# A change to a kernel

A Trainium2 kernel in Tile. Each change is traced through the code before it is run; then its result is given, and at the end why.

## The inputs

From the reference program:

~~~python
D_MODEL = 1024
BATCH = 1
SEQ = 256
DEPTH = 2
DEC_BATCH = 8
DEC_SEQ = 16
PAST_LEN = 128
CHUNK = 64
N_EVEN = (DEPTH + 1) // 2
N_ODD = DEPTH // 2
SC_WIDTH = D_MODEL // 2
SC_CONV = 3
FOX_HEADS = 8
HEAD_DIM = 64
FOX_WIDTH = FOX_HEADS * HEAD_DIM
Q_BLOCK = 128
EVEN_IN = 3 * SC_WIDTH + 3 * FOX_WIDTH + FOX_HEADS
FORGET_BIAS_INIT = 3.0
D_INNER = 2 * D_MODEL
SSM_HEAD_DIM = 64
SSM_HEADS = D_INNER // SSM_HEAD_DIM
SSM_GROUPS = 4
D_STATE = 128
SSM_CONV = 4
CONV_DIM = D_INNER + 2 * SSM_GROUPS * D_STATE
ODD_IN = D_INNER + CONV_DIM + SSM_HEADS
D_FF = 2816
FFN_CONV = 3
EPS = 1e-6
RESID_SCALE = (2 * DEPTH) ** -0.5
kernel_name = 'hybrid_stream_shortconv_fox_ssd_convffn'
~~~

The reference program's inputs, by name, type and shape:

~~~text
x_prompt: float32 [1, 256, 1024]
x_sample: float32 [8, 16, 1024]
cache_fox_k: float32 [1, 8, 128, 8, 64]
cache_fox_v: float32 [1, 8, 128, 8, 64]
cache_fox_logf: float32 [1, 8, 128, 8]
state_sconv: float32 [1, 8, 2, 512]
state_ssm_conv: float32 [1, 8, 3, 3072]
state_ssm: float32 [1, 8, 32, 64, 128]
state_ffn_conv: float32 [2, 8, 2, 2816]
norm_mix: float32 [2, 1024]
norm_ffn: float32 [2, 1024]
w_in_even: float32 [1, 1024, 3080]
conv_a_w: float32 [1, 3, 512]
q_norm: float32 [1, 64]
k_norm: float32 [1, 64]
b_forget: float32 [1, 8]
w_out_even: float32 [1, 1024, 1024]
w_in_odd: float32 [1, 1024, 5152]
ssm_conv_w: float32 [1, 4, 3072]
ssm_conv_b: float32 [1, 3072]
dt_bias: float32 [1, 32]
a_log: float32 [1, 32]
d_skip: float32 [1, 32]
ssm_norm: float32 [1, 2048]
w_out_odd: float32 [1, 2048, 1024]
w_up: float32 [2, 1024, 5632]
ffn_conv_w: float32 [2, 3, 2816]
ffn_conv_b: float32 [2, 2816]
w_down: float32 [2, 2816, 1024]
~~~

## The kernel

This version passes the check below. Parts that the changes do not touch are left out, as marked.

~~~python
from contextlib import ExitStack
import numpy as np
import concourse.bacc as bacc
import concourse.bass as bass
import concourse.tile as tile
from concourse import mybir
from concourse.bass_utils import run_bass_kernel_spmd
F32 = mybir.dt.float32
F32R = mybir.dt.float32r
I32 = mybir.dt.int32
AF = mybir.ActivationFunctionType
ALU = mybir.AluOpType
AX = mybir.AxisListType
PSUM = bass.MemoryType.PSUM
P = 128
NT = 384
KT = 8
NB, LB = 8, 16
NF = 22
EPS = 1e-6
NEG = -1.0e30
WC = 1024
FILL_E = 0.0
FILL_O = (1.4, 1.7, 1.7, 0.7)
RC = 1024
_COLS = [("g_mix", 16), ("g_ffn", 16), ("cva", 12), ("cvf", 132), ("cvfb", 44),
         ("cvs", 96), ("cvsb", 24), ("qg", 1), ("kg", 1), ("sng", 16), ("bf", 8), ("dtb", 32), ("alog", 32), ("dsk", 32)]
COL, NPRM = {}, 0
for _n, _w in _COLS:
    COL[_n] = NPRM
    NPRM += _w
_CST = [("ident", 128), ("T", 128), ("Ts", 128), ("U", 128), ("Us", 128), ("Tj", 16),
        ("caus", 128), ("smask", 16), ("bmask", 8), ("bmask4", 4), ("nid8", 8), ("nidS", 128), ("ones", 256)]
CCOL, NCST = {}, 0
for _n, _w in _CST:
    CCOL[_n] = (NCST, _w)
    NCST += _w
def _constants():
    c = np.zeros((P, NCST), np.float32)
    i = np.arange(P)
    k, q = i[:, None], i[None, :]
    same = (k // LB) == (q // LB)
    def put(name, a):
        o, w = CCOL[name]
        c[: a.shape[0], o:o + w] = a
# ... lines 46 to 49 left out
    put("Us", (k > q) & same)
    put("Tj", (i % LB)[:, None] <= np.arange(LB)[None, :])
    put("caus", np.where(q > k, NEG, 0.0))
    put("smask", np.where(np.arange(LB)[None, :] > (i % LB)[:, None], NEG, 0.0))
    put("bmask", (i // LB)[:, None] == np.arange(NB)[None, :])
    put("bmask4", ((i % 64) // LB)[:, None] == np.arange(4)[None, :])
    j8 = np.arange(8)
    h64 = np.full((P, 1), -1)
    h64[0:8, 0], h64[32:40, 0] = j8, j8
    put("nid8", np.where(h64 == j8[None, :], -1.0, 0.0))
    put("nidS", np.where(h64 == q // LB, -1.0, 0.0))
    put("ones", np.ones((P, 256)))
    return c
def _cols(v):
    return np.asarray(v).reshape(-1, P).T
def _pack(x):
# ... lines 66 to 69 left out
    blocks = []
    def fm(w, cols, kts=None):
        n = w.shape[0] // P
        for c in cols:
            for kt in (range(n) if kts is None else kts):
                blocks.append(w[kt * P:(kt + 1) * P, c:c + P])
    def tm(w, c):
        for kt in range(w.shape[0] // P):
            blocks.append(w[kt * P:(kt + 1) * P, c:c + 512])
# ... lines 79 to 86 left out
    def ffn(layer):
        wu, wd = x["w_up"][layer], x["w_down"][layer]
        for j in range(NF):
            fm(wu, (P * j, P * (NF + j)))
        fm(wd, range(0, 1024, P))
    ffn(0)
    wi, wo = x["w_in_odd"][0], x["w_out_odd"][0]
    def chan(g):
        fm(wi, (4096 + P * g, 4608 + P * g))
        fm(wi, range(2048 + 512 * g, 2560 + 512 * g, P))
    def out(g):
        for c in (0, 512):
            for kt in range(4 * g, 4 * g + 4):
                blocks.append(wo[kt * P:(kt + 1) * P, c:c + 512])
# ... lines 101 to 109 left out
    w = np.concatenate(blocks, 1)
    a["w"] = w.reshape(P, -1, RC).transpose(1, 0, 2)
    def small(w):
        return w.reshape(KT, P, -1).transpose(1, 0, 2).reshape(P, -1)
    a["wsm"] = np.concatenate([small(x["w_in_even"][0][:, 3072:]), small(x["w_in_odd"][0][:, 5120:])], 1)
    prm = np.zeros((P, NPRM), np.float32)
    def put(name, arr, off=0):
        o = COL[name] + off
        prm[:, o:o + arr.shape[1]] = arr
# ... lines 119 to 130 left out
    put("qg", np.tile(x["q_norm"][0], 2)[:, None])
    put("kg", np.tile(x["k_norm"][0], 2)[:, None])
    def row(v):
        return np.broadcast_to(np.asarray(v)[None, :], (P, len(v)))
    put("bf", row(x["b_forget"][0]))
    put("dtb", row(x["dt_bias"][0]))
# ... lines 137 to 140 left out
    a["krow"] = row(np.tile(x["k_norm"][0], 8))
    def state(s, n):
        b, t, f = s.shape
        return s.transpose(2, 0, 1).reshape(n, P, b, t).transpose(1, 0, 2, 3)
    a["st_sc"] = state(x["state_sconv"][0], 4)
    a["st_ssm"] = state(x["state_ssm_conv"][0], 24)
    a["st_ffn"] = np.stack([state(x["state_ffn_conv"][l], NF) for l in range(2)])
    ck = x["cache_fox_k"][0].reshape(NB, P, 4, P)
    a["kc"] = ck.transpose(0, 3, 2, 1)
    a["vc"] = x["cache_fox_v"][0].reshape(NB, P, 512)
    a["lfc"] = x["cache_fox_logf"][0].transpose(2, 0, 1)
    a["h0"] = x["state_ssm"][0].reshape(NB, 4, 512, P).transpose(0, 1, 3, 2)
    return {k: np.ascontiguousarray(v) for k, v in a.items()}
_OUT = {
# ... lines 155 to 158 left out
def _unpack(r):
    tok = r["o_y"].reshape(1024, NT).T
    y_p, y_s = tok[:256].reshape(1, 256, 1024), tok[256:].reshape(NB, LB, 1024)
    def split(t, n):
        t = t.reshape(NT, 8, n)
        return t[:256].reshape(1, 1, 256, 8, n), t[256:].reshape(1, NB, LB, 8, n)
# ... lines 165 to 168 left out
    def conv(t, w):
        f = t.transpose(1, 0, 2).reshape(-1, 9 * w)
        return f[:, :w].T[None], f[:, w:].reshape(-1, NB, w).transpose(1, 2, 0)
    psc, ssc = conv(r["o_sc"], 2)
    psm, ssm = conv(r["o_sm"], 3)
    pf, sf = zip(*[conv(r["o_ff"][l], 2) for l in range(2)])
    hp = r["o_hp"].transpose(0, 2, 1).reshape(1, 1, 32, 64, P)
    hs = r["o_hs"].transpose(0, 1, 3, 2).reshape(1, NB, 32, 64, P)
    out = (y_p, y_s, pk, pv, plf, psc[None], psm[None], hp, np.stack(pf),
           sk, sv, slf, ssc[None], ssm[None], hs, np.stack(sf))
    return tuple(np.ascontiguousarray(o) for o in out)
def build(nc, tc, d, stop=None):
    ctx = ExitStack()
    V, S, G, T = nc.vector, nc.scalar, nc.gpsimd, nc.tensor
    cp = ctx.enter_context(tc.tile_pool(name="cp", bufs=1))
    wraw = ctx.enter_context(tc.tile_pool(name="wraw", bufs=3))
    wsp = ctx.enter_context(tc.tile_pool(name="wsp", bufs=3))
    tiny = ctx.enter_context(tc.tile_pool(name="tiny", bufs=2))
    mm = ctx.enter_context(tc.tile_pool(name="mm", bufs=4, space=PSUM))
    aux = ctx.enter_context(tc.tile_pool(name="aux", bufs=4, space=PSUM))
    def pmm(name):
        return mm.tile([P, 512], F32, tag="mm", name=name)
    def paux(name):
        return aux.tile([P, 512], F32, tag="aux", name=name)
    X = cp.tile([P, KT, NT], F32, name="X")
    prm = cp.tile([P, NPRM], F32, name="prm")
    cst = cp.tile([P, NCST], F32, name="cst")
    nc.sync.dma_start(out=prm[:, 0:32], in_=d["prm"][:, 0:32])
    def C(name, n=P):
        o, w = CCOL[name]
        return cst[:n, o:o + w]
    def prc(name, i):
        o = COL[name] + i
        return prm[:, o:o + 1]
    def prr(name, n):
        return prm[:, COL[name]:COL[name] + n]
    Hh = cp.tile([P, KT, NT], F32R, name="Hh")
    Hl = cp.tile([P, KT, NT], F32R, name="Hl")
    R = cp.tile([P, NT], F32, name="R")
    acc = cp.tile([P, NT], F32, name="acc")
    def f32(ap):
        return ap.bitcast(F32)
    def tt(out, a, b, op, eng=None):
        (eng or V).tensor_tensor(out=out, in0=a, in1=b, op=op)
    def stt(out, a, s, b, op0, op1):
        V.scalar_tensor_tensor(out=out, in0=a, scalar=s, in1=b, op0=op0, op1=op1)
    def act(out, a, f, **kw):
        S.activation(out, a, f, **kw)
    def rsqrt(out, x, n, tag):
        yi = tiny.tile([P, n], I32, tag=tag + "i", name=tag + "i")
        V.tensor_scalar(out=yi, in0=x.bitcast(I32), scalar1=1, scalar2=None, op0=ALU.logical_shift_right)
        ym = tiny.tile([P, n], I32, tag=tag + "m", name=tag + "m")
        V.tensor_scalar(out=ym, in0=yi, scalar1=-1.0, scalar2=float(0x5F3759DF), op0=ALU.mult, op1=ALU.add)
        y = f32(ym[:, :])
        for i in range(3):
            a = tiny.tile([P, n], F32, tag=tag + "a", name=tag + "a")
            tt(a, y, y, ALU.mult)
            b = tiny.tile([P, n], F32, tag=tag + "b", name=tag + "b")
            stt(b, a, -0.5, x, ALU.mult, ALU.mult)
            o = out if i == 2 else tiny.tile([P, n], F32, tag=tag + "o", name=tag + "o")
            stt(o, b, 1.5, y, ALU.add, ALU.mult)
            y = o
    def log1pexp(x, n):
        def t(tag, bufs=1):
            return tiny.tile([P, n], F32, tag="l" + tag, name="l" + tag, bufs=bufs)
        na = t("a")
        stt(na, x, -1.0, x, ALU.mult, ALU.min)
        u = t("u")
        act(u, na, AF.Exp)
        den = t("a")
        V.tensor_scalar_add(den, u, 2.0)
# ... lines 240 to 254 left out
    class Weights:
        def __init__(self):
            self.tiles, self.made, self.raw, self.pos = {}, 0, None, 0
            self.gain, t = {}, 32 + 3 * NF + 6
            for g in range(5):
                t += 4 if g < 4 else 0
                if g:
                    self.gain.update({t + i: 4 * (g - 1) + 2 * (i % 2) for i in range(4)})
                    t += 4
                t += 6 if g < 3 else 0
            self.total = d["w"].shape[0] * (RC // WC)
        def make(self, first=False):
            t = self.made
            if t >= self.total:
                return
            self.made += 1
            h = t % (RC // WC)
            if h == 0:
                self.raw = wraw.tile([P, RC], F32, tag="raw", name="raw")
                for o in ((0, 512), (512, RC)) if first else ((0, RC),):
                    nc.sync.dma_start(out=self.raw[:, o[0]:o[1]], in_=d["w"][t // (RC // WC)][:, o[0]:o[1]])
            src = self.raw[:, h * WC:(h + 1) * WC]
            wh = wsp.tile([P, WC], F32R, tag="wh", name="wh")
            wl = wsp.tile([P, WC], F32R, tag="wl", name="wl")
            if t in self.gain:
                for i in range(2):
                    o, gn = slice(512 * i, 512 * i + 512), prc("sng", self.gain[t] + i)
                    act(wh[:, o], src[:, o], AF.Copy, scale=gn)
                    stt(wl[:, o], src[:, o], gn, f32(wh[:, o]), ALU.mult, ALU.subtract)
            else:
                for o in ((0, 512), (512, RC)) if first else ((0, RC),):
                    o = slice(*o)
                    act(wh[:, o], src[:, o], AF.Copy)
                    tt(wl[:, o], src[:, o], f32(wh[:, o]), ALU.subtract)
            self.tiles[t] = (wh, wl)
        def take(self, n=P):
            t, o = divmod(self.pos, WC)
            while self.made <= min(t + 1, self.total - 1):
                with tc.high_priority():
                    self.make()
            self.pos += n
            self.tiles.pop(t - 1, None)
            wh, wl = self.tiles[t]
            return wh[:, o:o + n], wl[:, o:o + n]
    W = Weights()
    for kt in range(KT):
        nc.sync.dma_start(out=X[:, kt, :], in_=d["x"][kt])
        if kt % 2 == 0 and kt < 6:
            W.make(first=kt == 0)
    nc.sync.dma_start(out=cst, in_=d["cst"])
    nc.sync.dma_start(out=prm[:, 32:], in_=d["prm"][:, 32:])
    ident = C("ident")
    identR = cp.tile([P, P], F32R, name="identR")
    V.tensor_copy(identR, ident)
    causR = cp.tile([P, P], F32R, name="causR")
    V.tensor_copy(causR, C("caus"))
    smaskR = cp.tile([P, LB], F32R, name="smaskR")
    V.tensor_copy(smaskR, C("smask"))
    nid8R = cp.tile([P, 8], F32R, name="nid8R")
    V.tensor_copy(nid8R, C("nid8"))
    nidSR = cp.tile([64, P], F32R, name="nidSR")
    V.tensor_copy(nidSR, C("nidS", 64))
    UR = cp.tile([P, P], F32R, name="UR")
    V.tensor_copy(UR, C("U"))
    def three(out, ah, al, bh, bl, start, stop):
        T.matmul(out, lhsT=ah, rhs=bh, start=start, stop=False)
        T.matmul(out, lhsT=ah, rhs=bl, start=False, stop=False)
        T.matmul(out, lhsT=al, rhs=bh, start=False, stop=stop)
    def run(gen):
        while True:
            try:
                next(gen)
            except StopIteration as e:
                return e.value
    class Fill:
        def __init__(self, gen, ratio):
            self.gen, self.ratio, self.due = gen, ratio, 0.0
        def __call__(self):
            self.due += self.ratio
            while self.due >= 1:
                self.due -= 1
                next(self.gen, None)
        def rest(self):
            for _ in self.gen:
                pass
    def fm_group(ps, mh, ml, kts, start=True, stop=True):
        kts = list(kts)
        for i, kt in enumerate(kts):
            wh, wl = W.take()
            three(ps[:, :NT], wh, wl, mh[:, kt, :], ml[:, kt, :],
                  start and i == 0, stop and i == len(kts) - 1)
            yield
    def tm_group(name):
        ps = [pmm(f"{name}{b}") for b in range(3)]
        for kt in range(KT):
            wh, wl = W.take(512)
            for b in range(3):
                o = slice(b * P, (b + 1) * P)
                three(ps[b], Hh[:, kt, o], Hl[:, kt, o], wh, wl, kt == 0, kt == KT - 1)
                yield
        return ps
    wsm = wraw.tile([P, RC], F32, tag="raw", name="wsm")[:, 0:320]
    nc.scalar.dma_start(out=wsm, in_=d["wsm"])
    wsh = cp.tile([P, 320], F32R, name="wsh")
    wsl = cp.tile([P, 320], F32R, name="wsl")
    act(wsh, wsm, AF.Copy)
    tt(wsl, wsm, f32(wsh[:, :]), ALU.subtract)
    def small_group(off, n, name, pool):
        ps = paux(name)
        for kt in range(KT):
            c = slice(off + kt * n, off + (kt + 1) * n)
            three(ps[:n, :NT], wsh[:, c], wsl[:, c], Hh[:, kt, :], Hl[:, kt, :], kt == 0, kt == KT - 1)
        t = pool.tile([P, NT], F32, tag="sq", name=name + "s", bufs=2)
        act(t[:n, :], ps[:n, :NT], AF.Copy)
        ps = paux(name + "t")
        for b in range(3):
            T.transpose(ps[:, b * n:(b + 1) * n], t[:n, b * P:(b + 1) * P], ident[:n, :n])
        return ps
    def norm_tile(kt, gain, layer, pool):
        g = prc(gain, 8 * layer + kt)
        act(Hh[:, kt, :], X[:, kt, :], AF.Copy, scale=g)
        stt(Hl[:, kt, :], X[:, kt, :], g, f32(Hh[:, kt, :]), ALU.mult, ALU.subtract)
        if kt == 0:
            act(acc, X[:, kt, :], AF.Square)
        else:
            sq = pool.tile([P, NT], F32, tag="sq", name="sq", bufs=2)
            act(sq, X[:, kt, :], AF.Square)
            tt(acc, acc, sq, ALU.add)
    def norm_factor(pool, square=False):
        ps = paux("ss")
        for b in range(3):
            T.matmul(ps[:, b:b + 1], lhsT=acc[:, b * P:(b + 1) * P], rhs=C("ones")[:, 0:1], start=True, stop=True)
        v = tiny.tile([P, 3], F32, tag="v", name="v")
        V.tensor_scalar(out=v, in0=ps[:, 0:3], scalar1=1.0 / 1024, scalar2=EPS, op0=ALU.mult, op1=ALU.add)
        r = tiny.tile([P, 3], F32, tag="r", name="r")
        rsqrt(r[:, :], v[:, :], 3, "rq")
        rows_of(r, R, pool)
        return r
    def rows_of(col, out, pool):
        D = pool.tile([P, NT], F32, tag="sq", name="D", bufs=2)
        for b in range(3):
            V.tensor_scalar_mul(D[:, b * P:(b + 1) * P], ident, col[:, b:b + 1])
        ps = paux("Rp")
        T.matmul(ps[:, :NT], lhsT=C("ones")[:, :P], rhs=D, start=True, stop=True)
        act(out, ps[:, :NT], AF.Copy)
    def residual(mt, ps):
        tt(X[:, mt, :], X[:, mt, :], ps[:, :NT], ALU.add)
    def tok_s(ap):
        return ap.rearrange("p (b t) -> p b t", t=LB)
    def padded(t, w):
        return t[:, 0:w + 256], t[:, w + 256:w + 256 + NB * (LB + w)].rearrange("p (b t) -> p b t", t=LB + w)
    def finish():
        ctx.close()
    ev = ExitStack()
    e0 = ev.enter_context(tc.tile_pool(name="e0", bufs=1))
    QT = e0.tile([P, 4, 256], F32, name="QT")
    Qb = e0.tile([P, 4, NB, 32], F32, name="Qb")
    KTt = e0.tile([P, 4, NT], F32, name="KTt")
    vt = e0.tile([P, 3, 512], F32, name="vt")
    yh = e0.tile([P, KT, NT], F32R, name="yh")
    yl = e0.tile([P, KT, NT], F32R, name="yl")
    cumP = e0.tile([P, 256], F32R, name="cumP")
    cumS = e0.tile([64, NB * 144], F32R, name="cumS")
    V.memset(f32(cumP[:, :]), 0.0)
    V.memset(f32(cumS[:, :]), 0.0)
    stsc = e0.tile([P, 4, NB, 2], F32, name="stsc")
    osc = e0.tile([P, 4, 18], F32, name="osc")
    V.memset(Qb.rearrange("p k b c -> p (k b c)"), 0.0)
    nc.scalar.dma_start(out=stsc, in_=d["st_sc"])
    e1s = ExitStack()
    e1 = e1s.enter_context(tc.tile_pool(name="e1", bufs=1))
    lfA = e1.tile([8, NB, 144], F32, name="lfA")
    nc.scalar.dma_start(out=lfA[:, :, 0:P], in_=d["lfc"])
    krow = e1.tile([P, 512], F32, name="krow")
    nc.scalar.dma_start(out=krow, in_=d["krow"])
    for kt in range(KT):
        norm_tile(kt, "g_mix", 0, e1)
    r = norm_factor(e1)
    R2 = e0.tile([P, NT], F32, name="R2")
    act(R2, R, AF.Square)
    r2 = tiny.tile([P, 3], F32, tag="r2", name="r2")
    tt(r2, r, r, ALU.mult)
    def heads(ap):
        return ap.rearrange("p (h e) -> p h e", e=64)
    def qk(name):
        ps = run(tm_group(name))
        raw = e1.tile([P, 3, 512], F32, tag="qk", name=name + "raw", bufs=2)
        ms = tiny.tile([P, 24], F32, tag="ms", name="ms")
        for b in range(3):
            sq = e1.tile([P, 512], F32, tag="hsq", name="hsq", bufs=2)
            act(sq, ps[b], AF.Square)
            V.tensor_copy(raw[:, b, :], ps[b])
            V.reduce_sum(out=ms[:, 8 * b:8 * b + 8], in_=heads(sq[:, :]), axis=AX.X)
        m3 = ms.rearrange("p (b h) -> p b h", h=8)
        t = tiny.tile([P, 24], F32, tag="ms2", name="ms2")
        t3 = t.rearrange("p (b h) -> p b h", h=8)
        tt(t3, m3, r2.unsqueeze(2).broadcast_to([P, 3, 8]), ALU.mult)
        v = tiny.tile([P, 24], F32, tag="ms3", name="ms3")
        V.tensor_scalar(out=v, in0=t, scalar1=1.0 / 64, scalar2=EPS, op0=ALU.mult, op1=ALU.add)
        s = tiny.tile([P, 24], F32, tag="hs", name="hs")
        rsqrt(s[:, :], v[:, :], 24, "hq")
        s2 = tiny.tile([P, 24], F32, tag="hs2", name="hs2")
        tt(s2.rearrange("p (b h) -> p b h", h=8), s.rearrange("p (b h) -> p b h", h=8),
           r.unsqueeze(2).broadcast_to([P, 3, 8]), ALU.mult)
        for b in range(3):
            tt(heads(raw[:, b, :]), heads(raw[:, b, :]),
               s2[:, 8 * b:8 * b + 8].unsqueeze(2).broadcast_to([P, 8, 64]), ALU.mult)
        return raw
    def to_features(src, name, fill=None):
        ps = paux(name)
        for i in range(4):
            T.transpose(ps[:, i * P:(i + 1) * P], src[:, i * P:(i + 1) * P], ident)
            if fill:
                fill()
        return ps.rearrange("p (k t) -> p k t", t=P)
    ps = small_group(0, 8, "f", e1)
    fx = tiny.tile([P, 24], F32, tag="fx", name="fx")
    for b in range(3):
        stt(fx[:, 8 * b:8 * b + 8], ps[:, 8 * b:8 * b + 8], r[:, b:b + 1], prr("bf", 8), ALU.mult, ALU.add)
    w = log1pexp(fx, 24)
    mn = tiny.tile([P, 24], F32, tag="mn", name="mn")
    V.tensor_scalar_min(mn, fx, 0.0)
    lf = e1.tile([P, 24], F32, name="lf")
# ... lines 478 to 482 left out
    lfP = e1.tile([8, 256], F32, name="lfP")
    V.tensor_copy(lfP, ps[0:8, 0:256])
    V.tensor_copy(lfA[:, :, P:P + LB], ps[0:8, 256:384].rearrange("p (b t) -> p b t", t=LB))
    on8 = C("ones", 8)
    cum = e1.tile([8, 256 + NB * 144], F32, name="cum")
    V.tensor_tensor_scan(cum[:, 0:256], on8, lfP, 0.0, ALU.mult, ALU.add)
    for b in range(NB):
        o = 256 + 144 * b
        V.tensor_tensor_scan(cum[:, o:o + 144], on8[:, 0:144], lfA[:, b, :], 0.0, ALU.mult, ALU.add)
    for dst, c in ((cumP, cum[:, 0:256]), (cumS, cum[:, 256:])):
        act(dst[0:8, :], c, AF.Copy)
        tt(dst[32:40, :], c, f32(dst[0:8, :]), ALU.subtract)
    qg8 = tiny.tile([P, 1], F32, tag="qg8", name="qg8")
    V.tensor_scalar_mul(qg8, prc("qg", 0), 0.125)
    q = qk("q")
    for b in range(3):
        ps = to_features(q[:, b, :], "qT")
        if b < 2:
            act(QT[:, :, b * P:(b + 1) * P], ps, AF.Copy, scale=qg8)
        else:
            for kt in range(4):
                for half in range(2):
                    rows = slice(64 * half, 64 * half + 64)
                    V.tensor_scalar_mul(Qb[rows, kt, :, 16 * half:16 * half + 16], tok_s(ps[rows, kt, :]), qg8[rows, :])
    k = qk("k")
    for b in range(3):
        ps = to_features(k[:, b, :], "kT")
        act(KTt[:, :, b * P:(b + 1) * P], ps, AF.Copy, scale=prc("kg", 0))
        tt(k[:, b, :], k[:, b, :], krow, ALU.mult, G)
        nc.gpsimd.dma_start(out=d["o_k"][b], in_=k[:, b, :])
    ps = run(tm_group("v"))
    for b in range(3):
        act(vt[:, b, :], ps[b], AF.Copy, scale=r[:, b:b + 1])
        nc.gpsimd.dma_start(out=d["o_v"][b], in_=vt[:, b, :])
    e1s.close()
    e2s = ExitStack()
    e2 = e2s.enter_context(tc.tile_pool(name="e2", bufs=2))
    def short_conv(i):
# ... lines 521 to 524 left out
        u = e2.tile([P, NT], F32, tag="cu", name="cu")
        tt(u, pu[:, :NT], R2, ALU.mult)
        pad = e2.tile([P, 402], F32, tag="cpad", name="cpad")
        pp_, ps_ = padded(pad, 2)
        G.memset(pp_[:, 0:2], 0.0)
        G.tensor_copy(ps_[:, :, 0:2], stsc[:, i])
        tt(pp_[:, 2:], pg[:, 0:256], u[:, 0:256], ALU.mult)
        tt(ps_[:, :, 2:], tok_s(pg[:, 256:384]), tok_s(u[:, 256:384]), ALU.mult)
        G.tensor_copy(osc[:, i, 0:2], pp_[:, 256:258])
        G.tensor_copy(osc[:, i, 2:18].rearrange("p (b t) -> p b t", t=2), ps_[:, :, 16:18])
        c = e2.tile([P, 402], F32, tag="cc", name="cc")
        act(c[:, 0:400], pad[:, 0:400], AF.Copy, scale=prc("cva", i))
        for t in (1, 2):
            stt(c[:, 0:400], pad[:, t:400 + t], prc("cva", 4 * t + i), c[:, 0:400], ALU.mult, ALU.add)
        gr = e2.tile([P, NT], F32, tag="cg", name="cg")
        tt(gr, pb[:, :NT], R, ALU.mult)
        a = e2.tile([P, NT], F32, tag="sq", name="ca")
        tt(a[:, 0:256], gr[:, 0:256], c[:, 0:256], ALU.mult)
        tt(tok_s(a[:, 256:384]), tok_s(gr[:, 256:384]),
           c[:, 258:402].rearrange("p (b t) -> p b t", t=18)[:, :, 0:16], ALU.mult)
        act(yh[:, i, :], a, AF.Copy)
        tt(yl[:, i, :], a, f32(yh[:, i, :]), ALU.subtract)
    ops = []
    def beside_attention():
        for i in range(4):
            yield from short_conv(i)
        nc.gpsimd.dma_start(out=d["o_sc"], in_=osc)
        for m in range(4):
            ops.append(pmm("op"))
            yield from fm_group(ops[m], yh, yl, range(0, 4), True, False)
    fill = Fill(beside_attention(), FILL_E)
    def softmax(ps3, out3, sums):
        n = len(sums)
        nm = tiny.tile([P, n], F32, tag="mx", name="mx")
        V.reduce_max(out=nm, in_=ps3, axis=AX.X, negate=True)
        for i in range(n):
            act(out3[:, i, :], ps3[:, i, :], AF.Exp, bias=nm[:, i:i + 1], accum_out=sums[i])
    for qb in range(2):
        nk = P * (qb + 1)
        nh = 512 // nk
        po = paux("po").rearrange("p (k t) -> p k t", t=P)
        for h0 in range(0, 8, 2 * nh):
# ... lines 567 to 575 left out
            for i in range(nh):
                for par in range(2):
                    kt = (h0 + 2 * i) // 2
                    rows = slice(64 * par, 64 * par + 64)
                    T.matmul(banks[par][:, i, :], lhsT=QT[rows, kt, qb * P:(qb + 1) * P], rhs=KTt[rows, kt, 0:nk],
                             start=False, stop=i == nh - 1)
                    fill()
            pts = []
            for par in range(2):
                pr = e2.tile([P, nh, nk], F32, tag="pr", name="pr")
                sm = tiny.tile([P, nh], F32, tag="sm", name="sm")
                softmax(banks[par], pr, [sm[:, i:i + 1] for i in range(nh)])
                rs = tiny.tile([P, nh], F32, tag="rs", name="rs")
# ... lines 589 to 596 left out
                ptt = e2.tile([P, 512], F32, tag="pts", name="pts", bufs=3)
# ... lines 598 to 611 left out
    pn = e2.tile([P, NB, LB], F32, name="pn", bufs=1)
    pTp = e2.tile([P, NB, P], F32, name="pTp", bufs=1)
    rS = e2.tile([P, NB], F32, name="rS", bufs=1)
    for b0 in range(0, NB, 3):
# ... lines 616 to 623 left out
        for i in range(nb):
            b = b0 + i
            kc = e0.tile([P, 4, P], F32, tag="kvc", name="kc", bufs=4)
# ... lines 627 to 637 left out
        pr = e2.tile([P, nb, 144], F32, tag="prs", name="prs")
        sm = tiny.tile([P, nb], F32, tag="sms", name="sms")
# ... lines 640 to 650 left out
    pnT = e2.tile([P, P], F32, name="pnT", bufs=1)
    V.tensor_copy(pnT, ps[:, 0:P])
    pTm = e2.tile([P, NB, P], F32, name="pTm", bufs=1)
    for b in range(NB):
        V.tensor_scalar_mul(pTm[:, b, :], pnT, C("bmask")[:, b:b + 1])
    for j in range(2):
        pa = paux("pa")
        for i in range(4):
            b = 4 * j + i
            vc = e0.tile([P, 512], F32, tag="kvc", name="vc", bufs=4)
# ... lines 661 to 668 left out
        ao = e2.tile([P, 4, P], F32, tag="ao", name="ao", bufs=1)
# ... lines 670 to 674 left out
        for half in range(2):
# ... lines 676 to 696 left out
    def ffn(layer, after, end):
        fs = ExitStack()
        fp = fs.enter_context(tc.tile_pool(name=f"f{layer}", bufs=2))
        hh = fp.tile([P, NF, NT], F32R, name="hh", bufs=1)
        hl = fp.tile([P, NF, NT], F32R, name="hl", bufs=1)
        st = fp.tile([P, NF, NB, 2], F32, name="st", bufs=1)
        so = fp.tile([P, NF, 18], F32, name="so", bufs=1)
        nc.gpsimd.dma_start(out=st, in_=d["st_ffn"][layer])
        for j in range(NF):
# ... lines 706 to 708 left out
            pad = fp.tile([P, 402], F32, tag="pad", name="pad")
# ... lines 710 to 716 left out
            c = fp.tile([P, 402], F32, tag="c", name="c")
# ... lines 718 to 722 left out
            s = fp.tile([P, 402], F32, tag="s", name="s")
            act(s[:, 0:400], c[:, 0:400], AF.Silu)
            gr = fp.tile([P, NT], F32, tag="gr", name="gr")
            tt(gr, pg[:, :NT], R, ALU.mult)
            hd = fp.tile([P, NT], F32, tag="hd", name="hd")
# ... lines 728 to 745 left out
    o0 = od.enter_context(tc.tile_pool(name="o0", bufs=1))
    o1 = od.enter_context(tc.tile_pool(name="o1", bufs=2))
    sts = o0.tile([P, 24, NB, 3], F32, name="sts")
    osm = o0.tile([P, 24, 27], F32, name="osm")
    nc.gpsimd.dma_start(out=sts, in_=d["st_ssm"])
    dt = o0.tile([P, 96], F32, name="dt")
    dA = o0.tile([P, 96], F32, name="dA")
    E = o0.tile([P, 512], F32, name="E")
    wdt = o0.tile([P, 96], F32, name="wdt")
    decS = o0.tile([P, 512], F32, name="decS")
    Cms = [o0.tile([P, NB, 32], F32, name=f"Cm{i}") for i in range(2)]
    for t in Cms:
        V.memset(t.rearrange("p b c -> p (b c)"), 0.0)
    def t512(tag, bufs=2, shape=(P, 512)):
        return o1.tile(list(shape), F32, tag=tag, name=tag + "_", bufs=bufs)
    def conv4(i, out):
        ps = pmm("xbc")
        yield from fm_group(ps, Hh, Hl, range(KT))
        pad = o1.tile([P, 411], F32, tag="pad", name="pad4")
# ... lines 765 to 771 left out
        c = o1.tile([P, 411], F32, tag="c", name="c4")
# ... lines 773 to 776 left out
        act(tok_s(out[:, 256:384]), c[:, 259:411].rearrange("p (b t) -> p b t", t=19)[:, :, 0:16], AF.Silu)
    ps = small_group(64, 32, "dt", o1)
    dx = tiny.tile([P, 96], F32, tag="dx", name="dx", bufs=1)
    for b in range(3):
        stt(dx[:, 32 * b:32 * b + 32], ps[:, 32 * b:32 * b + 32], r[:, b:b + 1], prr("dtb", 32), ALU.mult, ALU.add)
    w = log1pexp(dx, 96)
    mx = tiny.tile([P, 96], F32, tag="mxx", name="mxx", bufs=1)
    V.tensor_scalar_max(mx, dx, 0.0)
    stt(dt, w, 2.0, mx, ALU.mult, ALU.add)
    ea = tiny.tile([P, 32], F32, tag="ea", name="ea")
    act(ea, prr("alog", 32), AF.Exp)
    stt(dA.rearrange("p (b h) -> p b h", h=32), dt.rearrange("p (b h) -> p b h", h=32), -1.0,
        ea.unsqueeze(1).broadcast_to([P, 3, 32]), ALU.mult, ALU.mult)
    dAh = o0.tile([P, 64], F32R, name="dAh")
    dAl = o0.tile([P, 64], F32R, name="dAl")
    act(dAh, dA[:, 0:64], AF.Copy)
    tt(dAl, dA[:, 0:64], f32(dAh[:, :]), ALU.subtract)
    dAm = t512("h0", 7, (P, NB, 32))
    tt(dAm, dA[:, 64:96].unsqueeze(1).broadcast_to([P, NB, 32]),
       C("bmask").unsqueeze(2).broadcast_to([P, NB, 32]), ALU.mult)
    ps = paux("E")
    for b in range(3):
        a_ = dA[:, 32 * b:32 * b + 32]
        T.matmul(ps[:, 32 * b:32 * b + 32], lhsT=C("T" if b < 2 else "Ts"), rhs=a_, start=True, stop=True)
        T.matmul(ps[:, 96 + 32 * b:128 + 32 * b], lhsT=C("U" if b < 2 else "Us"), rhs=a_, start=True, stop=True)
    T.matmul(ps[:, 192:256], lhsT=C("ones")[:, :P], rhs=dA[:, 0:64], start=True, stop=True)
    T.matmul(ps[:, 256:512], lhsT=C("ones")[:, :P], rhs=dAm.rearrange("p b h -> p (b h)"), start=True, stop=True)
    act(E, ps, AF.Exp)
    tt(wdt, E[:, 96:192], dt, ALU.mult)
    tjd = t512("h0", 7, (P, 32, LB))
    tt(tjd, dA[:, 64:96].unsqueeze(2).broadcast_to([P, 32, LB]),
       C("Tj").unsqueeze(1).broadcast_to([P, 32, LB]), ALU.mult)
    ps = paux("sgS")
    T.matmul(ps, lhsT=C("Us"), rhs=tjd.rearrange("p h j -> p (h j)"), start=True, stop=True)
    act(decS, ps, AF.Exp)
    def channels(g):
        Bg, Cg = t512("B", 1, (P, NT)), t512("C", 2, (P, NT))
        yield from conv4(16 + g, Bg)
        yield from conv4(20 + g, Cg)
        ps = paux("cb")
        for b in range(3):
            o = slice(b * P, (b + 1) * P)
            T.matmul(ps[:, o], lhsT=Bg[:, o], rhs=Cg[:, o], start=True, stop=True)
        CB = t512("CB", 2, (P, 3, P))
        for b in range(3):
            tt(CB[:, b, :], ps[:, b * P:(b + 1) * P], C("T" if b < 2 else "Ts"), ALU.mult)
        ps = paux("bT")
        for b in range(3):
            T.transpose(ps[:, b * P:(b + 1) * P], Bg[:, b * P:(b + 1) * P], ident)
        Bt = t512("Bt", 2, (P, 2, P))
        act(Bt, ps[:, :256].rearrange("p (b n) -> p b n", n=P), AF.Copy)
        pB = ps[:, 256:384]
        Bd = t512("Bd", 1, (P, 2, P))
        for side in range(2):
            for half in range(2):
                act(Bd[64 * half:64 * half + 64, side, :], pB[64 * side:64 * side + 64, :], AF.Copy)
        Bh = o1.tile([P, NB, P], F32R, tag="Bh", name="Bh", bufs=1)
        for bb in range(NB):
            act(Bh[:, bb, :], Bd[:, bb // 4, :], AF.Copy, scale=C("bmask4")[:, bb % 4:bb % 4 + 1])
        B2 = o1.tile([P, P], F32R, tag="B2", name="B2", bufs=1)
        act(B2, pB, AF.Copy)
        Bl2 = t512("Bl2", 1, (P, P))
        tt(Bl2, pB, f32(B2[:, :]), ALU.subtract)
        Bl = o1.tile([P, NB, P], F32R, tag="Bl", name="Bl", bufs=1)
        tt(Bl, Bl2.unsqueeze(1).broadcast_to([P, NB, P]), C("bmask").unsqueeze(2).broadcast_to([P, NB, P]), ALU.mult, G)
        Cm = Cms[g % 2]
        c4 = Cg[:, 256:384].rearrange("p (j two t) -> p j two t", two=2, t=LB)
        for two in range(2):
            G.tensor_copy(Cm[:, two::2, 16 * two:16 * two + 16], c4[:, :, two, :])
        xt = t512("xt", 1, (P, 3, 512))
        for i in range(4):
            xf = t512("sq", 2, (P, NT))
            yield from conv4(4 * g + i, xf)
            ps = paux("xT")
            for b in range(3):
                T.transpose(ps[:, b * P:(b + 1) * P], xf[:, b * P:(b + 1) * P], ident)
            act(xt[:, :, i * P:(i + 1) * P], ps[:, :NT].rearrange("p (b n) -> p b n", n=P), AF.Copy)
        return Cg, Cm, CB, Bt, Bh, Bl, xt
    def bc64(ap):
        return ap.unsqueeze(2).broadcast_to([P, 8, 64])
    def scan(fill, after, g, Cg, Cm, CB, Bt, Bh, Bl, xt):
        h8 = slice(8 * g, 8 * g + 8)
        def col(t, b, off=0):
            return t[:, off + 32 * b + 8 * g:off + 32 * b + 8 * g + 8]
        ys, S0 = [], None
        for b in range(3):
            o = slice(b * P, (b + 1) * P)
            x3 = heads(xt[:, b, :])
            xdt = t512("xdt")
            tt(heads(xdt[:, :]), x3, bc64(col(dt, b)), ALU.mult)
            xw = t512("xw", 1)
            tt(heads(xw[:, :]), x3, bc64(col(wdt, b)), ALU.mult, G)
            if b == 2:
                xs = o1.tile([P, 2, 512], F32R, tag="xs", name="xs", bufs=1)
                for side in range(2):
                    own, other = slice(64 * side, 64 * side + 64), slice(64 - 64 * side, 128 - 64 * side)
                    act(xs[own, side, :], xw[own, :], AF.Copy)
                    tt(xs[other, side, :], xw[own, :], f32(xs[own, side, :]), ALU.subtract)
            y = t512("y", 4)
            tt(heads(y[:, :]), x3, bc64(prr("dsk", 32)[:, h8]), ALU.mult, G)
            mix = t512("mix", 1, (P, 8, P))
            if b < 2:
                for hf in range(2):
                    c0 = 32 * b + 8 * g + 4 * hf
                    ps = paux("sg")
                    for i, part in enumerate((dAh, dAl)):
                        td = o1.tile([P, 4, P], F32R, tag="tdr", name="tdr", bufs=2)
                        for h in range(4):
                            V.tensor_scalar_mul(td[:, h, :], C("T"), f32(part[:, c0 + h:c0 + h + 1]))
                        T.matmul(ps, lhsT=UR, rhs=td.rearrange("p h q -> p (h q)"), start=i == 0, stop=i == 1)
                        fill()
                    dec = t512("td", 2, (P, 4, P))
                    act(dec.rearrange("p h q -> p (h q)"), ps, AF.Exp)
                    tt(mix[:, 4 * hf:4 * hf + 4, :], dec, CB[:, b, :].unsqueeze(1).broadcast_to([P, 4, P]), ALU.mult)
            else:
                dsv = decS[:, 128 * g:128 * g + 128].rearrange("p (h j) -> p h j", j=LB)
                tt(mix.rearrange("p h (b j) -> p h b j", j=LB),
                   tok_s(CB[:, 2, :]).unsqueeze(1).broadcast_to([P, 8, NB, LB]),
                   dsv.unsqueeze(2).broadcast_to([P, 8, NB, LB]), ALU.mult)
            py = paux("y")
            for h in range(8):
                T.matmul(py[:, 64 * h:64 * h + 64], lhsT=mix[:, h, :], rhs=xdt[:, 64 * h:64 * h + 64],
                         start=True, stop=True)
                fill()
            tt(y, y, py, ALU.add)
            if b == 1:
                pi = paux("yi")
                T.matmul(pi, lhsT=Cg[:, o], rhs=S0, start=True, stop=True)
                fill()
            if b == 2:
                pi = paux("yi")
                for bb in (0, 2, 4, 6, 1, 3, 5, 7):
                    h0 = t512("h0", 7)
                    nc.sync.dma_start(out=h0, in_=d["h0"][bb, g])
                    rows = slice(32 * (bb // 2), 32 * (bb // 2) + 32)
                    T.matmul(pi[rows, :], lhsT=Cm[:, bb, :], rhs=h0, start=bb % 2 == 0, stop=bb % 2 == 1)
                    fill()
                    ph = paux("hn")
                    T.matmul(ph, lhsT=Bh[:, bb, :], rhs=xs[:, bb // 4, :], start=True, stop=False)
                    fill()
                    T.matmul(ph, lhsT=Bl[:, bb, :], rhs=xs[:, bb // 4, :], start=False, stop=True)
                    fill()
                    tt(heads(h0[:, :]), heads(h0[:, :]), bc64(E[:, 256 + 32 * bb + 8 * g:264 + 32 * bb + 8 * g]),
# ... lines 920 to 922 left out
            if b:
                yi = t512("yi", 1)
                tt(heads(yi[:, :]), heads(pi[:, :]), bc64(col(E, b)), ALU.mult)
                tt(y, y, yi, ALU.add)
            if b < 2:
                ph = paux("S")
                T.matmul(ph, lhsT=Bt[:, b, :], rhs=xw, start=True, stop=True)
                fill()
                if b == 0:
                    S0 = t512("S0", 1)
                    act(S0, ph, AF.Copy)
                else:
                    S1 = t512("h0", 7)
                    tt(heads(S1[:, :]), heads(S0[:, :]), bc64(E[:, 224 + 8 * g:232 + 8 * g]), ALU.mult)
                    tt(S1, S1, ph, ALU.add)
                    nc.gpsimd.dma_start(out=d["o_hp"][g], in_=S1)
            ys.append(y)
            after(b, y)
        return ys
    def project_z():
        ps = yield from tm_group("z")
        zs = t512("zs", 1, (P, 3, 512))
        for b in range(3):
            act(zs[:, b, :], ps[b], AF.Silu, scale=r[:, b:b + 1])
        return zs
    class Gate:
        def __init__(self, fill, got, late):
            self.fill, self.got, self.late, self.done, self.ys = fill, got, late, 0, []
            self.ssq = tiny.tile([P, 3], F32, tag="ssq", name="ssq")
            if late:
                self.y2 = [[o1.tile([P, n], F32R, tag=t, name="y2" + t, bufs=k)[:, 0:NT] for t, n, k in ts] for ts in (
                    (("B", NT, 1), ("C", NT, 2), ("CB", NT, 2), ("xw", 512, 1)),
                    (("pad", 411, 2), ("pad", 411, 2), ("c", 411, 2), ("c", 411, 2)))]
            else:
                t2 = [o1.tile([P, 4, NT], F32R, tag=t, name=t + "2", bufs=1) for t in ("yh", "yl")]
                self.y2 = [[t[:, i, :] for i in range(4)] for t in t2]
                self.y3 = t2
        def turn(self, b):
            ps = to_features(self.ys[b], "yT", self.fill)
            o = slice(b * P, (b + 1) * P)
            if self.late:
                for i in range(4):
                    yh, yl = self.y2[0][i][:, o], self.y2[1][i][:, o]
                    act(yh, ps[:, i, :], AF.Copy)
                    tt(yl, ps[:, i, :], f32(yh), ALU.subtract)
            else:
                yh, yl = self.y3
                act(yh[:, :, o], ps, AF.Copy)
                tt(yl[:, :, o], ps, f32(yh[:, :, o]), ALU.subtract)
        def part(self, b):
            y = self.ys[b]
            tt(y, y, self.got["z"][:, b, :], ALU.mult)
            if self.late:
                with tc.high_priority():
                    self.turn(b)
            act(t512("xdt"), y, AF.Square, accum_out=self.ssq[:, b:b + 1])
        def __call__(self, b, y):
            if y is not None:
                self.ys.append(y)
            while self.done < len(self.ys) and (self.late and "z" in self.got or y is None):
                self.part(self.done)
                self.done += 1
        def end(self):
            v = tiny.tile([P, 3], F32, tag="v", name="v")
            V.tensor_scalar(out=v, in0=self.ssq, scalar1=1.0 / 512, scalar2=EPS, op0=ALU.mult, op1=ALU.add)
            rg = tiny.tile([P, 3], F32, tag="rg", name="rg")
            rsqrt(rg[:, :], v[:, :], 3, "rq")
            if self.late:
                RG = t512("zs", 1, (P, NT))
                rows_of(rg, RG, o1)
                return *self.y2, RG
            for b in range(3):
                act(self.ys[b], self.ys[b], AF.Copy, scale=rg[:, b:b + 1])
                self.turn(b)
            return *self.y2, None
    def add_out(yh, yl, factor):
        for m0 in (0, 4):
            if factor is None:
                ps = [pmm("op") for _ in range(4)]
                for kt in range(4):
                    wh, wl = W.take(512)
                    for m in range(4):
                        o = slice(m * P, (m + 1) * P)
                        three(ps[m][:, :NT], wh[:, o], wl[:, o], yh[kt], yl[kt], kt == 0, kt == 3)
                        yield
                for m in range(4):
                    residual(m0 + m, ps[m])
            else:
                ws = [W.take(512) for _ in range(4)]
                for m in range(4):
                    ps = pmm("op")
                    for kt in range(4):
                        wh, wl = ws[kt]
                        o = slice(m * P, (m + 1) * P)
                        three(ps[:, :NT], wh[:, o], wl[:, o], yh[kt], yl[kt], kt == 0, kt == 3)
                        yield
                    o = t512("yi", 1, (P, NT))
                    tt(o, ps[:, :NT], factor, ALU.mult)
                    tt(X[:, m0 + m, :], X[:, m0 + m, :], o, ALU.add)
                    norm_tile(m0 + m, "g_ffn", 1, o1)
    cur, out = run(channels(0)), None
    for g in range(4):
        got = {}
        def beside_scan():
            got["z"] = yield from project_z()
            if g:
                yield from add_out(*out)
            if g < 3:
                got["next"] = yield from channels(g + 1)
        fill = Fill(beside_scan(), FILL_O[g])
        gate = Gate(fill, got, g == 3)
        scan(fill, gate, g, *cur)
        if "z" not in got:
            fill.rest()
        gate(None, None)
        now = gate.end()
        fill.rest()
        out, cur = now, got.get("next")
    nc.gpsimd.dma_start(out=d["o_sm"], in_=osm)
    run(add_out(*out))
    r = norm_factor(o1)
    od.close()
    if stop == "odd":
        return finish()
    def store(mt, p):
        nc.sync.dma_start(out=d["o_y"][mt], in_=X[:, mt, :])
    ffn(1, store, lambda p: None)
    finish()
def kernel(**inputs):
    arrays = _pack(inputs)
    nc = bacc.Bacc("TRN2", target_bir_lowering=False, num_devices=1)
    d = {k: nc.dram_tensor(k, v.shape, mybir.dt.from_np(v.dtype), kind="ExternalInput").ap()
         for k, v in arrays.items()}
    for k, s in _OUT.items():
        d[k] = nc.dram_tensor(k, s, F32, kind="ExternalOutput").ap()
    with tile.TileContext(nc) as tc:
        build(nc, tc, d)
    r = run_bass_kernel_spmd(nc, [arrays], core_ids=[0])
    return _unpack(r.results[0])
~~~

## The check

Each version is built for the chip and then run in the instruction-level simulator with its race detector on. The run must end, and the outputs must be finite and agree with the reference within bounds. A version can fail by a data race, a semaphore race, a deadlock, NaN or inf, wrong values, a read of memory that it has not written, or a refusal by the build. The simulator fills memory that was never written with NaN and refuses most reads of bytes that still belong to an earlier tile. Tile gives a tile its slot at its first write; tiles of one tag take their slots in the order in which the code first writes them, while other ready work may be reordered; a deadlock over slots is found when the kernel is built. The race detector takes semaphore waits and drains, with what follows from them, as order. Queue order serves between TensorE's matmuls and transposes, except in the row-tile case below; on another engine it does not order a compute instruction's write after an earlier compute instruction's read, whatever the distance. It also counts as data races, when nothing orders them, two engines on one PSUM bank and 32-partition quadrant, reads included; two matmuls from different row tiles of one tiling mode into one bank and quadrant; and two Pool instructions in which different Q7 cores both read or both write the same 16 partitions, the cores being counted from each operand's start partition. A wait on an engine's compute instruction covers its earlier compute instructions. Most reads of SBUF or PSUM bytes last written under another tensor's name are refused, padding included.

## Change 1, to the kernel above

~~~diff
--- before.py
+++ after.py
@@ -21,7 +21,7 @@
 NEG = -1.0e30
 WC = 1024
 FILL_E = 0.0
-FILL_O = (1.4, 1.7, 1.7, 0.7)
+FILL_O = (1.5, 1.6, 1.6, 0.7)
 RC = 1024
 _COLS = [("g_mix", 16), ("g_ffn", 16), ("cva", 12), ("cvf", 132), ("cvfb", 44),
          ("cvs", 96), ("cvsb", 24), ("qg", 1), ("kg", 1), ("sng", 16), ("bf", 8), ("dtb", 32), ("alog", 32), ("dsk", 32)]
@@ -296,6 +296,9 @@
             self.tiles.pop(t - 1, None)
             wh, wl = self.tiles[t]
             return wh[:, o:o + n], wl[:, o:o + n]
+    warm = tiny.tile([P, 1], F32, tag="warm", name="warm", bufs=1)
+    V.memset(warm, 0.0)
+    act(warm, warm, AF.Exp)
     W = Weights()
     for kt in range(KT):
         nc.sync.dma_start(out=X[:, kt, :], in_=d["x"][kt])
@@ -353,12 +356,8 @@
                 three(ps[b], Hh[:, kt, o], Hl[:, kt, o], wh, wl, kt == 0, kt == KT - 1)
                 yield
         return ps
-    wsm = wraw.tile([P, RC], F32, tag="raw", name="wsm")[:, 0:320]
-    nc.scalar.dma_start(out=wsm, in_=d["wsm"])
     wsh = cp.tile([P, 320], F32R, name="wsh")
     wsl = cp.tile([P, 320], F32R, name="wsl")
-    act(wsh, wsm, AF.Copy)
-    tt(wsl, wsm, f32(wsh[:, :]), ALU.subtract)
     def small_group(off, n, name, pool):
         ps = paux(name)
         for kt in range(KT):
@@ -420,15 +419,19 @@
     stsc = e0.tile([P, 4, NB, 2], F32, name="stsc")
     osc = e0.tile([P, 4, 18], F32, name="osc")
     V.memset(Qb.rearrange("p k b c -> p (k b c)"), 0.0)
-    nc.scalar.dma_start(out=stsc, in_=d["st_sc"])
     e1s = ExitStack()
     e1 = e1s.enter_context(tc.tile_pool(name="e1", bufs=1))
     lfA = e1.tile([8, NB, 144], F32, name="lfA")
-    nc.scalar.dma_start(out=lfA[:, :, 0:P], in_=d["lfc"])
     krow = e1.tile([P, 512], F32, name="krow")
-    nc.scalar.dma_start(out=krow, in_=d["krow"])
     for kt in range(KT):
         norm_tile(kt, "g_mix", 0, e1)
+    wsm = e1.tile([P, 320], F32, name="wsm")
+    nc.sync.dma_start(out=wsm, in_=d["wsm"])
+    nc.sync.dma_start(out=lfA[:, :, 0:P], in_=d["lfc"])
+    nc.sync.dma_start(out=krow, in_=d["krow"])
+    nc.sync.dma_start(out=stsc, in_=d["st_sc"])
+    act(wsh, wsm, AF.Copy)
+    tt(wsl, wsm, f32(wsh[:, :]), ALU.subtract)
     r = norm_factor(e1)
     R2 = e0.tile([P, NT], F32, name="R2")
     act(R2, R, AF.Square)
@@ -895,8 +898,10 @@
                    dsv.unsqueeze(2).broadcast_to([P, 8, NB, LB]), ALU.mult)
             py = paux("y")
             for h in range(8):
-                T.matmul(py[:, 64 * h:64 * h + 64], lhsT=mix[:, h, :], rhs=xdt[:, 64 * h:64 * h + 64],
-                         start=True, stop=True)
+                for half in range(2):
+                    o = slice(64 * half, 64 * half + 64)
+                    T.matmul(py[o, 64 * h:64 * h + 64], lhsT=mix[:, h, o], rhs=xdt[:, 64 * h:64 * h + 64],
+                             start=True, stop=True)
                 fill()
             tt(y, y, py, ALU.add)
             if b == 1:
@@ -949,15 +954,14 @@
         def __init__(self, fill, got, late):
             self.fill, self.got, self.late, self.done, self.ys = fill, got, late, 0, []
             self.ssq = tiny.tile([P, 3], F32, tag="ssq", name="ssq")
-            if late:
+            if not late:
+                self.y3 = [o1.tile([P, 4, NT], F32R, tag=t, name=t + "2", bufs=1) for t in ("yh", "yl")]
+                self.y2 = [[t[:, i, :] for i in range(4)] for t in self.y3]
+        def turn(self, b):
+            if self.late and b == 0:
                 self.y2 = [[o1.tile([P, n], F32R, tag=t, name="y2" + t, bufs=k)[:, 0:NT] for t, n, k in ts] for ts in (
-                    (("B", NT, 1), ("C", NT, 2), ("CB", NT, 2), ("xw", 512, 1)),
+                    (("B", NT, 1), ("C", NT, 2), ("CB", NT, 2), ("tdr", 512, 2)),
                     (("pad", 411, 2), ("pad", 411, 2), ("c", 411, 2), ("c", 411, 2)))]
-            else:
-                t2 = [o1.tile([P, 4, NT], F32R, tag=t, name=t + "2", bufs=1) for t in ("yh", "yl")]
-                self.y2 = [[t[:, i, :] for i in range(4)] for t in t2]
-                self.y3 = t2
-        def turn(self, b):
             ps = to_features(self.ys[b], "yT", self.fill)
             o = slice(b * P, (b + 1) * P)
             if self.late:
@@ -979,7 +983,7 @@
         def __call__(self, b, y):
             if y is not None:
                 self.ys.append(y)
-            while self.done < len(self.ys) and (self.late and "z" in self.got or y is None):
+            while self.done < len(self.ys) and (y is None or self.late and b > 0 and "z" in self.got):
                 self.part(self.done)
                 self.done += 1
         def end(self):
@@ -1016,7 +1020,7 @@
                         o = slice(m * P, (m + 1) * P)
                         three(ps[:, :NT], wh[:, o], wl[:, o], yh[kt], yl[kt], kt == 0, kt == 3)
                         yield
-                    o = t512("yi", 1, (P, NT))
+                    o = t512("y", 4, (P, NT))
                     tt(o, ps[:, :NT], factor, ALU.mult)
                     tt(X[:, m0 + m, :], X[:, m0 + m, :], o, ALU.add)
                     norm_tile(m0 + m, "g_ffn", 1, o1)
~~~

### Trace

1. Hunks in order.
 - `FILL_O` becomes (1.5, 1.6, 1.6, 0.7): emission interleaving in groups 0 to 2.
 - `warm`: new `tiny` tile [P,1], bufs=1; a memset, then an in-place Exp.
 - `wsm` leaves `wraw` tag "raw"; its load and its two readers are removed there.
 - The scalar-queue loads of `stsc`, `lfA` and `krow` move to the sync queue after the `norm_tile` loop; `wsm` becomes an `e1` tile [P,320], and its readers follow.
 - In `scan`, the `py` matmul is split into two 64-column halves, introducing a slice named `o`.
 - `Gate`: the late `y2` tiles are made in `turn(0)`, with tag "tdr" replacing "xw".
 - `Gate.__call__`: late processing also requires `b > 0`.
 - `add_out`: the scaled output uses tag "y" (bufs 4) in place of "yi" (bufs 1).

2. Fill ratios. Do they bring a single-buffered tile forward past a reader it waits on? Visible fill calls in b=0: four in the "sg" loops, eight in `py`, one after "S", so 13. For b=1 there is one more for "yi", so 14. Through b=1 that is 27 calls. At 1.5 the generator has advanced 40 times for g=0: 24 for z and 16 for the B and C convolutions. The code after the C convolution, which writes `Bh` (bufs=1), starts at advance 41, in call 28, inside b=2's `py` loop. At 1.4, 27 calls give 37 advances, and advance 41 comes in call 30, the same loop. The `hn` matmuls that still read the old `Bh` do not depend on the new `Bh`, so they can proceed and release it. The first `xt` write comes after 48 advances, in call 33 at 1.5. By then `xdt`, `xw` and `y` of b=2 have been emitted from the old `xt`. No cycle arises here.

3. `warm`. `V.memset(warm, 0.0)` writes the column before `act(warm, warm, AF.Exp)` reads it. Both operands are SBUF fp32, and Tile orders vector to scalar through the tile's accesses. Exp of 0 is 1. The helpers `act` and `tiny` are defined above this point. It closes.

4. `wsm` and the moved loads. `nc.sync.dma_start(out=wsm, in_=d["wsm"])` precedes `act(wsh, wsm, AF.Copy)` and the `tt` into `wsl`. `small_group(0, 8, "f", e1)`, the first reader of `wsh`, comes later. `krow` is loaded before `tt(k[:, b, :], ..., krow, ...)`; `lfA[:, :, 0:P]` before the scans, with columns 128 to 143 written by the printed copy; `stsc` before `short_conv`. The "raw" tag merely loses a user. `e1` grows by 1280 bytes per partition; the complete total cannot be formed.

5. The `Gate` change. For g=3, `after(0, y)` appends and skips, since `b > 0` is false. With z ready, `after(1, y)` runs parts 0 and 1, and `turn(0)` creates `y2`. If z is not ready, `gate(None, None)` takes the `y is None` arm first, so `b > 0` is never evaluated on None. Both `td` uses of "tdr" occur for b<2 only, so their readers are all emitted before any `turn`. The tag's shape [P,4,P] and the new [P,512] are both 2048 bytes. "C" and "CB" have two slots, and the live `Cg` and `CB` of g=3 hold only one each. `channels` does not run again, so "B", "pad" and "c" are free. These tiles introduce no slot cycle.

6. `add_out`. Tag "y" has four slots; three are held by g=3's `ys` until their turns and squares. `run(add_out(*out))` is emitted after `gate.end()`, so those reads precede it. The tile [P,NT] fits the 512-wide slot. It closes.

7. The split itself. For h=0, half=0, `lhsT=mix[:, 0, 0:64]` gives 64 columns, and `py[0:64, 0:64]` takes 64 partitions; half=1 gives `mix[:, 0, 64:128]` into `py[64:128, 0:64]`. The middle trip h=4 covers columns 256 to 319, and h=7 covers 448 to 511. Could `start=True` in one half destroy the other? The Trainium skill's page on PSUM says the flag clears bits, not data, over the bank and only the quadrants written. Each half owns two quadrants and nothing accumulates. K stays 128, so both use the same full row span. `py` itself is correct.

8. The name `o`. At the top of the trip over b stands `o = slice(b * P, (b + 1) * P)`. The new loop executes `o = slice(64 * half, 64 * half + 64)` in the same function, with no new Python scope. After h=7, half=1, `o` is slice(64, 128). Does anything below still need the block slice? For b=1 the next printed use is `T.matmul(pi, lhsT=Cg[:, o], rhs=S0, start=True, stop=True)`. Before the change it read `Cg[:, 128:256]`, a [128,128] stationary operand. Now it reads `Cg[:, 64:128]`, a [128,64] operand.

9. Consequence at b=1, g=0. `pi = paux("yi")` is [128,512], `S0` is [128,512], and the product `lhsT.T @ rhs` is [64,512]. The output operand names 128 partitions while the stationary operand supplies 64 columns. This is an inconsistent matmul, met while the instruction is constructed. No later line resets `o` before this use. For b=0 no printed later use exists; for b=2 the products use `rows` and `Cm`, `Bh`, `Bl`.

10. Could it get past construction? If only 64 columns were written, `tt(heads(yi[:, :]), heads(pi[:, :]), ...)` would still read all 128 partitions, so `pi[64:128]` would be read without this tile having written it. Even the lower half would use tokens 64 to 127 in place of 128 to 191. The Trainium skill does not say which build check compares stationary columns with output partitions, so refusal is the likelier first form, with an unwritten read behind it.

11. Weighing. Unseen parts of `scan`, `conv4`, `short_conv` and the packing cannot undo this, because the overwritten `o` and its use are both printed. The loads, Gate and tag changes hold up. The fault is certain on every schedule, at the first group's b=1. The forecast is a build refusal over the mismatched matmul shapes; an unwritten PSUM read is the alternative.

Verdict before the run: the build refuses it (chance of passing: 3 in 100).

### Result

The version was refused by the build.

~~~text
AssertionError: matmul output partition dimension mismatch: expected 64 (lhsT free dimension), but got 128
  line 1063, in kernel: build(nc, tc, d)
  line 1038, in build: scan(fill, gate, g, *cur)
  line 909, in scan: T.matmul(pi, lhsT=Cg[:, o], rhs=S0, start=True, stop=True)
~~~

## Trying a fix

Steps 8 and 9 found this fault: the halves loop over `py` leaves `o` at slice(64, 128), so `lhsT=Cg[:, o]` at b == 1 supplies the message's expected 64 columns, while `pi` has the 128 partitions that it got. The halves need a name of their own, `hs`, which `scan` does not otherwise print.

~~~diff
--- before.py
+++ after.py
@@ -900,6 +900,6 @@
             for h in range(8):
                 for half in range(2):
-                    o = slice(64 * half, 64 * half + 64)
-                    T.matmul(py[o, 64 * h:64 * h + 64], lhsT=mix[:, h, o], rhs=xdt[:, 64 * h:64 * h + 64],
+                    hs = slice(64 * half, 64 * half + 64)
+                    T.matmul(py[hs, 64 * h:64 * h + 64], lhsT=mix[:, h, hs], rhs=xdt[:, 64 * h:64 * h + 64],
                              start=True, stop=True)
                 fill()
~~~

With `hs` for the halves, `o` stays the block slice and `Cg[:, 128:256]` supplies 128 columns to `pi`. The patch adds no tile and no space. The build stopped in `scan`, so it had not yet reached the late `Gate` tiles or the second use of tag "y"; a slot deadlock or a space overrun there could still show, as could an ordering fault in the moved loads. The trace's arguments on those parts look sound, which makes a pass likely. Chance of passing: 77 in 100.

The patched version passed the check.

The run confirms that renaming the half slice to `hs` cures the fault; it adds no order and gives up no part of the change, since both halves of the split stay. The other hunks passed only together with it, so none is proven alone, and the patched version was not run on a chip. Renaming the block slice and its use in `Cg[:, o]` would be another place to mend.

## Why change 1 failed

Python gives a `for` body no scope of its own, so a name assigned in it keeps its last value in the rest of the function until it is assigned again. That the product is lhsT transposed times rhs, so that the stationary columns set the output's partitions, is on the Trainium skill's TensorE page. Before the change the `py` loop assigned nothing to `o`, which protected the later `Cg[:, o]`.

On a chip. The build refuses this version, so no program exists and nothing reaches a chip.

The trace in hindsight. The forecast of a build refusal was right. Steps 8 and 9 decided it, by following `o` past the new loop and recomputing the operand's shape.

Step 10 left open whether the build compares stationary columns with output partitions, and called refusal only likelier; the message settles that it does. The unwritten read of `pi[64:128]` was never reached, and the patched version lacks it because `o` keeps the block slice. Step 4 calls `small_group` the first reader of `wsh`, but the `tt` into `wsl` reads it before that, through `f32(wsh[:, :])`; this changes nothing in the outcome, since the `act` that writes `wsh` stands before both. The conclusions of steps 2 to 7 on ratios, loads, tags and quadrant bits concern code that the repair leaves as it was, apart from the slice's name, and the passing run of the patched version agrees with them in the simulator.

To carry over. When an edit adds a loop that assigns a short name such as `o` inside a long Python function, check every use that can follow before the name is assigned again. Recompute each operand's shape with the value that the loop leaves behind.
